# Output-norm tail of the delta-rule chunk: operations limited to the chunk's real width, and the square and the copy of the output reordered

A Trainium2 kernel in raw Bass, reviewed for correctness before it was run.

## The reference

~~~python
import jax, jax.numpy as jnp
from jax import lax
import numpy as np
D_MODEL = 2048
BATCH = 1
SEQ = 512
DEPTH = 1
DEC_BATCH = 1
DEC_SEQ = 32
PAST_LEN = 512
CHUNK = 64
D_MIX = D_MODEL
POOL_WIDTH = D_MIX // 2
POOL_WINDOWS = (2, 4, 8, 16)
POOL_GROUP = POOL_WIDTH // len(POOL_WINDOWS)
POOL_HIST = max(POOL_WINDOWS) - 1
DN_WIDTH = D_MIX - POOL_WIDTH
DN_HEAD_DIM = 128
DN_HEADS = DN_WIDTH // DN_HEAD_DIM
CONV_WIDTH = 4
CONV_HIST = CONV_WIDTH - 1
IN_PROJ = POOL_WIDTH + 3 * DN_WIDTH + 2 * DN_HEADS + DN_WIDTH
N_MEM = 256
MEM_HEADS = 4
MEM_HEAD_DIM = D_MODEL // MEM_HEADS
PEER_HEADS = 8
N_KEYS = 128
N_EXPERTS = N_KEYS * N_KEYS
PEER_QUERY = 256
PEER_HALF = PEER_QUERY // 2
PEER_TOPK = 16
PEER_BLOCK = 128
EPS = 1e-6
kernel_name = "streaming_pool_deltanet_peer_step"
def _rmsnorm(x, g):
    xf = x.astype(jnp.float32)
    y = xf * lax.rsqrt(jnp.mean(xf * xf, axis=-1, keepdims=True) + EPS)
    return (y * g.astype(jnp.float32)).astype(x.dtype)
def _l2norm(x):
    xf = x.astype(jnp.float32)
    return xf * lax.rsqrt(jnp.sum(xf * xf, axis=-1, keepdims=True) + EPS)
def _pool_mixer(u, hist, w_pool, pool_scale, start):
    L = u.shape[1]
    u_ext = jnp.concatenate([hist.astype(u.dtype), u], axis=1)
    cs = jnp.pad(jnp.cumsum(u_ext.astype(jnp.float32), axis=1), ((0, 0), (1, 0), (0, 0)))
    end = cs[:, POOL_HIST + 1:POOL_HIST + 1 + L]
    pos = start + jnp.arange(L, dtype=jnp.int32)
    outs = []
    for gi, w in enumerate(POOL_WINDOWS):
        sl = slice(gi * POOL_GROUP, (gi + 1) * POOL_GROUP)
        wsum = end[..., sl] - cs[:, POOL_HIST + 1 - w:POOL_HIST + 1 - w + L, sl]
        count = jnp.minimum(pos + 1, w).astype(jnp.float32)
        mix = wsum / count[None, :, None] - u[..., sl].astype(jnp.float32)
        outs.append(jnp.einsum('blc,cd->bld', mix.astype(u.dtype), w_pool[gi]))
    out = jnp.concatenate(outs, axis=-1) * pool_scale
    return out, u_ext[:, -POOL_HIST:]
def _short_conv(hist, xin, w):
    L = xin.shape[1]
    ext = jnp.concatenate([hist.astype(xin.dtype), xin], axis=1)
    out = ext[:, 0:L] * w[0]
    for i in range(1, CONV_WIDTH):
        out = out + ext[:, i:i + L] * w[i]
    return jax.nn.silu(out), ext[:, -CONV_HIST:]
def _gated_delta_chunked(q, k, v, g, beta, S0):
    B, L, H, d = q.shape
    n = L // CHUNK
    def to_chunks(t):
        t = t.reshape((B, n, CHUNK, H) + t.shape[3:])
        return jnp.moveaxis(t, 3, 1)
    q, k, v, g, beta = (to_chunks(t) for t in (q, k, v, g, beta))
    gam = jnp.cumsum(g, axis=-1)
    tril = jnp.tril(jnp.ones((CHUNK, CHUNK), bool))
    strict = jnp.tril(jnp.ones((CHUNK, CHUNK), bool), -1)
    decay = jnp.exp(jnp.where(tril, gam[..., :, None] - gam[..., None, :], -jnp.inf))
    kb = k * beta[..., None]
    A = jnp.where(strict, jnp.einsum('bhntd,bhnsd->bhnts', kb, k) * decay, 0.0)
    lhs = A + jnp.eye(CHUNK, dtype=A.dtype)
    rhs = jnp.concatenate([v * beta[..., None], kb * jnp.exp(gam)[..., None]], axis=-1)
    sol = lax.linalg.triangular_solve(lhs, rhs, left_side=True, lower=True)
    u_val, w_k = sol[..., :d], sol[..., d:]
    att = jnp.einsum('bhntd,bhnsd->bhnts', q, k) * decay
    q_dec = q * jnp.exp(gam)[..., None]
    k_dec = k * jnp.exp(gam[..., -1:] - gam)[..., None]
    g_last = jnp.exp(gam[..., -1])
    xs = tuple(jnp.moveaxis(t, 2, 0) for t in (u_val, w_k, att, q_dec, k_dec, g_last))
    def step(S, inp):
        uc, wc, ac, qc, kc, gc = inp
        v_new = uc - jnp.einsum('bhtk,bhkv->bhtv', wc, S)
        o = jnp.einsum('bhtk,bhkv->bhtv', qc, S) + jnp.einsum('bhts,bhsv->bhtv', ac, v_new)
        S = S * gc[..., None, None] + jnp.einsum('bhtk,bhtv->bhkv', kc, v_new)
        return S, o
    S, o = lax.scan(step, S0, xs)
    o = jnp.moveaxis(o, 0, 2).reshape(B, H, L, d)
    return jnp.moveaxis(o, 1, 2), S
def _deltanet_mixer(qkv, a, b, z, conv_hist, S0, conv_w, a_log, dt_bias, norm_dn):
    B, L, _ = qkv.shape
    c, new_conv = _short_conv(conv_hist, qkv, conv_w)
    q, k, v = jnp.split(c, 3, axis=-1)
    shp = (B, L, DN_HEADS, DN_HEAD_DIM)
    q = _l2norm(q.reshape(shp)) * (DN_HEAD_DIM ** -0.5)
    k = _l2norm(k.reshape(shp))
    v = v.reshape(shp).astype(jnp.float32)
    beta = jax.nn.sigmoid(b.astype(jnp.float32))
    g = -jnp.exp(a_log.astype(jnp.float32)) * jax.nn.softplus(a.astype(jnp.float32) + dt_bias.astype(jnp.float32))
    pad = (-L) % CHUNK
    if pad:
        p4 = ((0, 0), (0, pad), (0, 0), (0, 0))
        p3 = ((0, 0), (0, pad), (0, 0))
        q, k, v = jnp.pad(q, p4), jnp.pad(k, p4), jnp.pad(v, p4)
        g, beta = jnp.pad(g, p3), jnp.pad(beta, p3)
    o, S = _gated_delta_chunked(q, k, v, g, beta, S0.astype(jnp.float32))
    o = o[:, :L]
    o = _rmsnorm(o, norm_dn) * jax.nn.silu(z.reshape(shp).astype(jnp.float32))
    return o.reshape(B, L, DN_WIDTH).astype(qkv.dtype), new_conv, S.astype(S0.dtype)
def _mem_kv(mem, norm_mem, w_mk, w_mv):
    B, M, _ = mem.shape
    m = _rmsnorm(mem, norm_mem)
    k = jnp.einsum('bmd,de->bme', m, w_mk).reshape(B, M, MEM_HEADS, MEM_HEAD_DIM)
    v = jnp.einsum('bmd,de->bme', m, w_mv).reshape(B, M, MEM_HEADS, MEM_HEAD_DIM)
    return k, v
def _mem_attend(h, mk, mv, w_mq, w_mo):
    B, L, _ = h.shape
    q = jnp.einsum('bld,de->ble', h, w_mq).reshape(B, L, MEM_HEADS, MEM_HEAD_DIM)
    s = jnp.einsum('blhd,bmhd->bhlm', q, mk).astype(jnp.float32) * (MEM_HEAD_DIM ** -0.5)
    p = jax.nn.softmax(s, axis=-1).astype(mv.dtype)
    o = jnp.einsum('bhlm,bmhd->blhd', p, mv).reshape(B, L, D_MODEL)
    return jnp.einsum('bld,de->ble', o, w_mo)
def _peer(h, w_pq, sub_keys, u_experts, v_experts):
    B, L, D = h.shape
    t = h.reshape(-1, D)
    T = t.shape[0]
    pad = (-T) % PEER_BLOCK
    t = jnp.pad(t, ((0, pad), (0, 0))).reshape(-1, PEER_BLOCK, D)
    def block(xb):
        qh = jnp.einsum('td,de->te', xb, w_pq).reshape(PEER_BLOCK, PEER_HEADS, 2, PEER_HALF)
        s = jnp.einsum('thcd,hckd->thck', qh, sub_keys).astype(jnp.float32)
        sv, si = lax.top_k(s, PEER_TOPK)
        cand = (sv[:, :, 0, :, None] + sv[:, :, 1, None, :]).reshape(PEER_BLOCK, PEER_HEADS, -1)
        cid = (si[:, :, 0, :, None] * N_KEYS + si[:, :, 1, None, :]).reshape(PEER_BLOCK, PEER_HEADS, -1)
        top_s, top_pos = lax.top_k(cand, PEER_TOPK)
        eid = jnp.take_along_axis(cid, top_pos, axis=-1)
        gate = jax.nn.softmax(top_s, axis=-1)
        ue = u_experts[eid]
        act = jax.nn.gelu(jnp.einsum('thkd,td->thk', ue, xb).astype(jnp.float32), approximate=False)
        coef = (gate * act).astype(xb.dtype)
        ve = v_experts[eid]
        return jnp.einsum('thk,thkd->td', coef, ve)
    out = lax.map(block, t).reshape(-1, D)[:T]
    return out.reshape(B, L, D)
def _layer(x, pool_hist, conv_hist, S0, mem_k, mem_v, start, lw):
    (norm_mix, w_in, w_pool, pool_scale, conv_w, a_log, dt_bias, norm_dn, w_out,
     norm_xattn, w_mq, w_mo, norm_ffn, w_pq, sub_keys, u_experts, v_experts) = lw
    h = _rmsnorm(x, norm_mix)
    proj = jnp.einsum('bld,de->ble', h, w_in)
    off = POOL_WIDTH + 3 * DN_WIDTH
    u_pool = proj[..., :POOL_WIDTH]
    qkv = proj[..., POOL_WIDTH:off]
    a = proj[..., off:off + DN_HEADS]
    b = proj[..., off + DN_HEADS:off + 2 * DN_HEADS]
    z = proj[..., off + 2 * DN_HEADS:]
    pool_out, new_pool = _pool_mixer(u_pool, pool_hist, w_pool, pool_scale, start)
    dn_out, new_conv, new_S = _deltanet_mixer(qkv, a, b, z, conv_hist, S0, conv_w, a_log, dt_bias, norm_dn)
    x = x + jnp.einsum('ble,ed->bld', jnp.concatenate([pool_out, dn_out], axis=-1), w_out)
    x = x + _mem_attend(_rmsnorm(x, norm_xattn), mem_k, mem_v, w_mq, w_mo)
    x = x + _peer(_rmsnorm(x, norm_ffn), w_pq, sub_keys, u_experts, v_experts)
    return x, new_pool, new_conv, new_S
def setup_inputs(seed: int = 0) -> dict:
    key = jax.random.key(seed)
    ks = jax.random.split(key, 32)
    f32 = jnp.float32
    def nrm(k, shape, scale):
        return jax.random.normal(k, shape, f32) * scale
    def gain(k, shape):
        return 1.0 + 0.02 * jax.random.normal(k, shape, f32)
    dt = jnp.exp(jax.random.uniform(ks[20], (DEPTH, DN_HEADS), f32, np.log(1e-3), np.log(1e-1)))
    return {
        "x_prompt": nrm(ks[0], (BATCH, SEQ, D_MODEL), 1.0),
        "mem_prompt": nrm(ks[1], (BATCH, N_MEM, D_MODEL), 1.0),
        "x_sample": nrm(ks[2], (DEC_BATCH, DEC_SEQ, D_MODEL), 1.0),
        "cache_pool": nrm(ks[3], (DEPTH, DEC_BATCH, POOL_HIST, POOL_WIDTH), 1.0),
        "cache_conv": nrm(ks[4], (DEPTH, DEC_BATCH, CONV_HIST, 3 * DN_WIDTH), 1.0),
        "state_dn": nrm(ks[5], (DEPTH, DEC_BATCH, DN_HEADS, DN_HEAD_DIM, DN_HEAD_DIM), 0.1),
        "cache_mem_k": nrm(ks[6], (DEPTH, DEC_BATCH, N_MEM, MEM_HEADS, MEM_HEAD_DIM), 1.0),
        "cache_mem_v": nrm(ks[7], (DEPTH, DEC_BATCH, N_MEM, MEM_HEADS, MEM_HEAD_DIM), 1.0),
        "norm_mix": gain(ks[8], (DEPTH, D_MODEL)),
        "w_in": nrm(ks[9], (DEPTH, D_MODEL, IN_PROJ), D_MODEL ** -0.5),
        "w_pool": nrm(ks[10], (DEPTH, len(POOL_WINDOWS), POOL_GROUP, POOL_GROUP), POOL_GROUP ** -0.5),
        "pool_scale": gain(ks[11], (DEPTH, POOL_WIDTH)),
        "conv_w": nrm(ks[12], (DEPTH, CONV_WIDTH, 3 * DN_WIDTH), CONV_WIDTH ** -0.5),
        "a_log": jnp.log(jax.random.uniform(ks[13], (DEPTH, DN_HEADS), f32, 1.0, 16.0)),
        "dt_bias": dt + jnp.log(-jnp.expm1(-dt)),
        "norm_dn": gain(ks[14], (DEPTH, DN_HEAD_DIM)),
        "w_out": nrm(ks[15], (DEPTH, D_MIX, D_MODEL), D_MIX ** -0.5),
        "norm_xattn": gain(ks[16], (DEPTH, D_MODEL)),
        "norm_mem": gain(ks[17], (DEPTH, D_MODEL)),
        "w_mq": nrm(ks[18], (DEPTH, D_MODEL, D_MODEL), D_MODEL ** -0.5),
        "w_mk": nrm(ks[19], (DEPTH, D_MODEL, D_MODEL), D_MODEL ** -0.5),
        "w_mv": nrm(ks[21], (DEPTH, D_MODEL, D_MODEL), D_MODEL ** -0.5),
        "w_mo": nrm(ks[22], (DEPTH, D_MODEL, D_MODEL), D_MODEL ** -0.5),
        "norm_ffn": gain(ks[23], (DEPTH, D_MODEL)),
        "w_pq": nrm(ks[24], (DEPTH, D_MODEL, PEER_HEADS * PEER_QUERY), D_MODEL ** -0.5),
        "sub_keys": nrm(ks[25], (DEPTH, PEER_HEADS, 2, N_KEYS, PEER_HALF), PEER_HALF ** -0.5),
        "u_experts": nrm(ks[26], (DEPTH, N_EXPERTS, D_MODEL), D_MODEL ** -0.5),
        "v_experts": nrm(ks[27], (DEPTH, N_EXPERTS, D_MODEL), PEER_HEADS ** -0.5),
        "norm_final": gain(ks[28], (D_MODEL,)),
    }
def reference(x_prompt, mem_prompt, x_sample, cache_pool, cache_conv, state_dn, cache_mem_k, cache_mem_v,
              norm_mix, w_in, w_pool, pool_scale, conv_w, a_log, dt_bias, norm_dn, w_out,
              norm_xattn, norm_mem, w_mq, w_mk, w_mv, w_mo,
              norm_ffn, w_pq, sub_keys, u_experts, v_experts, norm_final):
    xp, xs = x_prompt, x_sample
    Bp = x_prompt.shape[0]
    pool_p, conv_p, dn_p, mk_p, mv_p = [], [], [], [], []
    pool_s, conv_s, dn_s = [], [], []
    for l in range(DEPTH):
        lw = (norm_mix[l], w_in[l], w_pool[l], pool_scale[l], conv_w[l], a_log[l], dt_bias[l], norm_dn[l],
              w_out[l], norm_xattn[l], w_mq[l], w_mo[l], norm_ffn[l], w_pq[l], sub_keys[l],
              u_experts[l], v_experts[l])
        mk, mv = _mem_kv(mem_prompt, norm_mem[l], w_mk[l], w_mv[l])
        zp = jnp.zeros((Bp, POOL_HIST, POOL_WIDTH), xp.dtype)
        zc = jnp.zeros((Bp, CONV_HIST, 3 * DN_WIDTH), xp.dtype)
        zs = jnp.zeros((Bp, DN_HEADS, DN_HEAD_DIM, DN_HEAD_DIM), xp.dtype)
        xp, np_, nc_, ns_ = _layer(xp, zp, zc, zs, mk, mv, 0, lw)
        pool_p.append(np_); conv_p.append(nc_); dn_p.append(ns_); mk_p.append(mk); mv_p.append(mv)
        xs, np2, nc2, ns2 = _layer(xs, cache_pool[l], cache_conv[l], state_dn[l],
                                   cache_mem_k[l], cache_mem_v[l], PAST_LEN, lw)
        pool_s.append(np2); conv_s.append(nc2); dn_s.append(ns2)
    y_prompt = _rmsnorm(xp, norm_final)
    y_sample = _rmsnorm(xs, norm_final)
    return (y_prompt, y_sample,
            jnp.stack(pool_p), jnp.stack(conv_p), jnp.stack(dn_p), jnp.stack(mk_p), jnp.stack(mv_p),
            jnp.stack(pool_s), jnp.stack(conv_s), jnp.stack(dn_s))
_drawn_inputs = setup_inputs
def setup_inputs(seed=0):
    import zlib
    import numpy as np
    out = dict(_drawn_inputs(seed))
    spreads = {}
    factors = {'pool_scale': 3.142,
     'norm_dn': 3.977,
     'norm_xattn': 8.0,
     'norm_mem': 2.838,
     'norm_final': 7.468,
     'norm_ffn': 6.23}
    for name, (base, spread) in spreads.items():
        noise = np.random.default_rng([zlib.crc32(name.encode()), seed]).standard_normal(out[name].shape)
        drawn = base * np.exp(spread * noise) if base else spread * noise
        out[name] = __import__('jax').numpy.asarray(drawn.astype(out[name].dtype))
    for name, factor in factors.items():
        out[name] = (out[name] * factor).astype(out[name].dtype)
    return out
~~~

## The kernel before

This version passed the check below.

Parts that the change does not touch are left out, as marked.

~~~python
from contextlib import ExitStack
import numpy as np
import concourse.bass as bass
from concourse import mybir
F32 = mybir.dt.float32
F32R = mybir.dt.float32r
U32 = mybir.dt.uint32
ALU = mybir.AluOpType
ACT = mybir.ActivationFunctionType
AX_X = mybir.AxisListType.X
P = 128
D = 2048
KT = D // P
TP, TS = 512, 32
T = TP + TS
HALF = T // 2
NCH = 5
TPAD = NCH * P
M = 256
EPS = 1e-6
HEADS = 8
LEVELS = 7
MH, MHT = 4, 4
MEM_SCALE = float(MHT * P) ** -0.5
TOPK = 16
GRP = 4
NGRP = P // GRP
LOWEST = -3.0e38
PRIME = 1
# ... lines 30 to 41 left out
UNITS = V0 + P
Z_AT, AB_AT, POOL_AT, QKV_AT = (u - Z0 for u in (Z0, AB0, POOL0, QKV0))
MK_AT = OUT0 - Z0
AHEAD = 8
BEHIND = 4
FILL_AT = MK_AT + AHEAD
FILL = 6
TC = 32
V_MIX, V_XATTN, V_MEM, V_FFN, V_FINAL = (16 * i for i in range(5))
V_POOL = 80
V_CONV = V_POOL + 8
V_DN = V_CONV + 96
V_EPS = V_DN + 1
V_ALOG = V_EPS + 1
V_DT = V_ALOG + 8
NV = V_DT + 8
C_ID = 0
C_ONE = C_ID + P
C_CUM = C_ONE + P
C_LEV = C_CUM + P
C_IOTA = C_LEV + LEVELS * P
C_CNT = C_IOTA + P
C_VALID = C_CNT + 64
NC = C_VALID + NCH * HEADS
# ... lines 66 to 92 left out
def build(nc, a):
    es = ExitStack()
    def sem(name):
        return es.enter_context(nc.semaphore(name))
# ... lines 97 to 110 left out
    XR = start
    HR = XR + 4 * KT * T
    RR = HR + 8 * KT * T
    CR = RR + 6 * 4 * KT * P
    WR = -(-(CR + 4 * (NC + NV + 4 * NCH * HEADS) + 256) // 64) * 64
    W_SIZE = nc.sbuf_usable_end - WR
    NR_SIZE = 8 * 4 * T
    NR = (nc.sbuf_usable_end - NR_SIZE) // 64 * 64
    H_SIZE = 8 * KT * T
# ... lines 120 to 141 left out
    pu = es.enter_context(nc.psum_tensor("pu", [P, 2, 2, 512], F32))
    pm = es.enter_context(nc.psum_tensor("pm", [P, 2, 2, 512], F32))
    SLOT = [t[:, s].rearrange("p b n -> p (b n)") for t in (pu, pm) for s in (0, 1)]
# ... lines 145 to 147 left out
    qkv_s = nc.dram_tensor("qkv_s", (24, P, TPAD), F32, kind="Internal").ap()
    q_s = nc.dram_tensor("q_s", (KT, P, TPAD), F32, kind="Internal").ap()
    z_s = nc.dram_tensor("z_s", (P, 8, T), F32, kind="Internal").ap()
    pooled_s = nc.dram_tensor("pooled_s", (P, 8, T), F32, kind="Internal").ap()
    x_s = nc.dram_tensor("x_s", (P, KT, T), F32, kind="Internal").ap()
    h_s = nc.dram_tensor("h_s", (P, P, T), F32, kind="Internal").ap()
    gate_s = nc.dram_tensor("gate_s", (NGRP, P, T * GRP), F32, kind="Internal").ap()
# ... lines 155 to 172 left out
    def split_lo(eng, u, slot, how=None):
        eng.wait_ge(hi_ready, u + 1)
        (how or nc.vector).tensor_tensor(wlo[:, slot], raw[:, slot], whi[:, slot].bitcast(F32), ALU.subtract).then_inc(lo_ready, 1)
    def products(outs, terms, first=True, last=True, before=None, after=None, step=None):
        for n, (wh, wl, xs) in enumerate(terms):
            if before:
# ... lines 179 to 219 left out
    def act_square(act, src, k, s, n, base):
        act.wait_ge(squares_summed, (k - s) + (base + PRIME))
        nc.scalar.activation(squares[:, s, 0:n], row(src, k), ACT.Square).then_inc(squared, 1)
    def sum_squares(eng, k, s, n, base, how=None):
        eng.wait_ge(squared, k + (base + 1))
# ... lines 225 to 235 left out
    with nc.Block() as block:
        @block.sync
        def _(sp):
            sp.dma_start(vecs[:], a["vecs"]).then_inc(vecs_loaded, 16)
            for j in range(4):
                if j % 2 == 0:
# ... lines 242 to 251 left out
    class Norm:
# ... lines 253 to 258 left out
        def act(self, act):
# ... lines 260 to 263 left out
            act.wait_ge(scale_logged, 5)
            nc.scalar.activation(rinv[:, 0:self.n], rinv[:, 0:self.n], ACT.Exp, scale=-0.5).then_inc(scale_ready, 1)
        def dve(self, dve):
            dve.wait_ge(scale_ready, 5)
# ... lines 268 to 280 left out
    CL = 3 + TP + 3 + TS
# ... lines 282 to 286 left out
    PH = 15
    PL = PH + TP + PH + TS
# ... lines 289 to 300 left out
    NG = NCH * HEADS
# ... lines 302 to 307 left out
    with nc.Block() as block:
# ... lines 309 to 316 left out
        def _(pe):
# ... lines 318 to 323 left out
            pe.wait_ge(set_loaded, 16)
            unit_product(pe, Z_AT, 0, before=lambda k: pe.wait_ge(next_lo, k + 1))
            unit_product(pe, Z_AT + 1, 1, before=total)
            with pe.Fori(1, 4) as i:
# ... lines 328 to 331 left out
        def _(act):
# ... lines 333 to 341 left out
            for j in range(4):
                act.wait_ge(x_loaded[j], 16)
                for k in range(4 * j, 4 * j + 4):
                    nc.scalar.activation(xhi[:, k], x[:, k], ACT.Copy, scale=gain(k)).then_inc(next_hi, 1)
                for k in range(4 * j, 4 * j + 4):
                    act_square(act, x, k, k % 2, T, 0)
# ... lines 348 to 353 left out
            act.wait_ge(scale_logged, 1)
            nc.scalar.activation(scale, scale, ACT.Exp, scale=-0.5).then_inc(scale_ready, 1)
            ahead(0, 1)
            gated(0, 0)
# ... lines 358 to 363 left out
        def _(dve):
# ... lines 365 to 367 left out
            def scaled_z(i, s):
                u, slot, _ = unit(Z_AT, i, s)
                finished(dve, u + 1)
                nc.vector.tensor_tensor(in_two(z_in[s]), both(slot), in_two(scale), ALU.mult).then_inc(psum_free, 1)
            split_lo(dve, 0, 0)
            dve.wait_ge(squares_summed, PRIME)
# ... lines 374 to 424 left out
    def act_decays(act):
        act.wait_ge(g_chain, 4)
        nc.scalar.activation(gt[2][:], gt[1][:], ACT.Exp).then_inc(g_act, 1)
        act.wait_ge(g_act, 1)
        nc.scalar.activation(gt[3][:], gt[2][:], ACT.Ln, bias=1.0).then_inc(g_act, 1)
        nc.scalar.activation(gt[5][:, 0:HEADS], vecs[:, V_ALOG:V_ALOG + HEADS], ACT.Exp)
        nc.scalar.activation(beta[:].rearrange("p (c h) -> p c h", c=NCH), ab[:, :, 8:16], ACT.Sigmoid).then_inc(g_act, 1)
    with nc.Block() as block:
# ... lines 433 to 450 left out
        def _(pe):
            unit_product(pe, AB_AT, AB_AT % 2)
            for g in range(5):
                if g < 4:
                    for s in (0, 1):
# ... lines 456 to 462 left out
                        elif (g, s) == (0, 1):
                            pe.wait_ge(decay_ready, 1)
                            nc.tensor.matmul(pm[:, 1, 0, 0:NG], cum, gcol[:], start=True, stop=True).then_inc(decay_summed, 1)
                g -= 1
                if g < 0:
# ... lines 468 to 481 left out
        def _(act):
            split_hi(act, POOL_AT % 2, POOL_AT // 2 + 1, AB_AT)
            for g in range(5):
# ... lines 485 to 495 left out
                for d in (0, 1) if g >= 0 else ():
                    act.wait_ge(mixed, 2 * g + d + 1)
                    scale = vecs[:, V_POOL + 2 * g + d:V_POOL + 2 * g + d + 1]
                    nc.scalar.activation(in_two(cat[:, 2 * g + d]), pm[:, d, :, 0:HALF], ACT.Copy, scale=scale).then_inc(mixed_out, 1)
        @block.vector
        def _(dve):
# ... lines 502 to 510 left out
            for g in range(4):
                for s in (0, 1):
# ... lines 513 to 520 left out
                    nc.vector.tensor_copy(e[:, S0 - PH:S0], phist[:, j])
                    nc.vector.tensor_tensor(e[:, S0:PL], out[:, 1, TP - HALF:HALF], scale[:, TP:T], ALU.mult).then_inc(psum_free, 1)
                    taken(dve, POOL_AT + j)
                    cur = e
# ... lines 525 to 550 left out
    def act_qkv(act, u, slot, i, s):
# ... lines 552 to 554 left out
        nc.scalar.activation(convd[:, s, 0:TP], acc[3][:, 0:TP], ACT.Silu)
        nc.scalar.activation(convd[:, s, TP:T], acc[3][:, TP + 3:TP + 3 + TS], ACT.Silu).then_inc(silu_done, 1)
    def pool_qkv(pool, u, slot, i, s):
        j = 2 * i + s
# ... lines 559 to 593 left out
    MEM_TILES = {18: range(0, 4), 19: range(4, 7), 20: range(7, 10), 21: range(10, 13), 22: range(13, 16), 23: ()}
    k_stored = [primed["k_stored0"], primed["k_stored1"]]
    HALF_WAY = KT // 2
    LAST = 11
    with nc.Block() as block:
# ... lines 599 to 623 left out
        def _(pe):
            def total(k):
                if k == KT // 2:
                    pe.wait_ge(mem_summed, KT + 2)
                    nc.tensor.matmul(pm[:, 0, 0, 0:M], ones, mem_sum[:], start=True, stop=True).then_inc(total_ready, 1)
            with pe.Fori(0, HALF_WAY) as i:
                for s in (0, 1):
# ... lines 631 to 646 left out
        def _(act):
# ... lines 648 to 653 left out
            with act.Fori(0, HALF_WAY) as i:
                for s in (0, 1):
                    project(i, s)
                    act.wait_ge(mem_summed, 2 * i + (s + 1))
                    nc.scalar.activation(mem_squares[:, s], row(mem, 2 * i + s), ACT.Square).then_inc(mem_squared, 1)
            for s in (0, 1):
                project(HALF_WAY, s)
            act.wait_ge(total_ready, 2)
            nc.scalar.activation(mem_scale[:], pm[:, 0, 0, 0:M], ACT.Ln, scale=1.0 / D, bias=vecs[:, V_EPS:V_EPS + 1]).then_inc(scale_logged, 1)
            act.wait_ge(scale_logged, 2)
            nc.scalar.activation(mem_scale[:], mem_scale[:], ACT.Exp, scale=-0.5).then_inc(scale_ready, 1)
            act.wait_ge(cat_parked, 32)
            for i in range(HALF_WAY + 1, LAST + 1):
                for s in (0, 1):
                    project(i, s)
                    for k in MEM_TILES[2 * i + s]:
                        act.wait_ge(mem_scaled, k + 1)
                        nc.scalar.copy(memhi[:, k], mem[:, k]).then_inc(mem_hi, 1)
            for n in range(BEHIND):
                u, s = MK_AT + n, n % 2
                split_hi(act, (u + 1) % 2, (u + 1) // 2 + 1, u)
                finished(act, u + 1)
                act.wait_ge(k_stored[s], 16 * (n // 2) + PRIME)
                nc.scalar.copy(k_out[:, s], pu[:, u % 2, 0, 0:M]).then_inc(psum_free, 1)
        @block.vector
        def _(dve):
            def project(i, s):
# ... lines 681 to 683 left out
                dve_qkv(dve, u, slot, i, s)
            nc.vector.tensor_copy(scale_kept[:], scale).then_inc(scale_copied, 1)
            nc.vector.memset(mem_sum[:], 0.0).then_inc(mem_summed, 2)
            dve.wait_ge(scale_copied, 1)
# ... lines 688 to 696 left out
            for i in range(HALF_WAY + 1, LAST + 1):
                for s in (0, 1):
                    for k in MEM_TILES[2 * i + s]:
                        nc.vector.scalar_tensor_tensor(mem[:, k], mem[:, k], vecs[:, V_MEM + k:V_MEM + k + 1], mem_scale[:], ALU.mult, ALU.mult).then_inc(mem_scaled, 1)
                    project(i, s)
                    for k in MEM_TILES[2 * i + s]:
# ... lines 703 to 713 left out
    S_sample = deltanet(nc, es, sem, region, a, dict(
        s_stored=s_stored,
        HR=HR, H_SIZE=H_SIZE, WR=WR, W_SIZE=W_SIZE, consts=consts, vecs=vecs, gcol=gcol, beta=beta, gcum=gcum, egcum=egcum, cat=cat,
        SLOT=SLOT, qkv_s=qkv_s, ident=ident, ones=ones, cum=cum, primed=primed,
# ... lines 718 to 720 left out
    class Split:
        cat_hi = sem("cat_hi")
        cat_lo = [sem("cat_lo0"), sem("cat_lo1")]
        def sp(self, sp):
            sp.dma_start(a["dn_sample"].rearrange("h p n -> p h n"), S_sample[:]).then_inc(s_stored, 16)
            for j in range(4):
                for s in (0, 1):
# ... lines 728 to 735 left out
        def act(self, act):
            with act.Fori(0, KT) as k:
                nc.scalar.copy(row(xhi, k), row(cat, k)).then_inc(self.cat_hi, 1)
        def lower(self, eng, how, s):
            with eng.Fori(0, KT // 2) as i:
# ... lines 741 to 755 left out
    def residual_and_projection(run, base, gain, split=None, first_head=None, renormalise=False):
# ... lines 757 to 760 left out
        LAST = KT // 2 - 1
# ... lines 762 to 764 left out
        with nc.Block() as block:
# ... lines 766 to 792 left out
            def _(act):
# ... lines 794 to 800 left out
                def upper(k):
                    nc.scalar.activation(xhi[:, k], x[:, k], ACT.Copy, scale=column(k)).then_inc(next_hi, 1)
                if split:
                    split.act(act)
# ... lines 805 to 824 left out
                act.wait_ge(scale_logged, run + 3)
                nc.scalar.activation(rinv[:], rinv[:], ACT.Exp, scale=-0.5).then_inc(scale_ready, 1)
                project(0, 1)
                with act.Fori(1, LAST) as i:
# ... lines 829 to 832 left out
                if renormalise:
                    for k in range(KT):
# ... lines 835 to 838 left out
                        else:
                            finished(act, base2 + KT)
                        nc.scalar.copy(xhi[:, k], normal(k)).then_inc(renormed_hi, 1)
            @block.vector
            def _(dve):
# ... lines 844 to 879 left out
                def rescale(out, k):
                    nc.vector.scalar_tensor_tensor(out, row(x, k), vecs[:, bass.ds(k + gain, 1)], rinv[:], ALU.mult, ALU.mult).then_inc(rescaled, 1)
                with dve.Fori(1, LAST) as i:
                    for s in (0, 1):
# ... lines 884 to 938 left out
    STRETCH = 8
    ROUTED = NCH * STRETCH
    TCH = T // TC
    CHUNK_UNITS = 4
    TABLED = ROUTED + CHUNK_UNITS * TCH
# ... lines 944 to 1082 left out
    ROUTE_LINKS = 23
    QUADS = TC // 4
# ... lines 1085 to 1127 left out
    with nc.Block() as block:
# ... lines 1129 to 1184 left out
        def _(act):
            with act.Fori(0, NCH) as t:
                for m in range(STRETCH):
                    hidden_act(act, 0, STRETCH, t, m)
                    if m == STRETCH - 2:
                        act.wait_ge(less_max, t + 1)
                        nc.scalar.activation(ex[:], v2[:], ACT.Exp).then_inc(exped, 1)
            with act.Fori(0, (P - ROUTED) // 2) as i:
                for m in (0, 1):
# ... lines 1194 to 1213 left out
    VU = KT // 4
# ... lines 1215 to 1228 left out
    def act_coef(act, g, s, q):
        act.wait_ge(coef_ready, g * GRP + (q + 1))
        nc.scalar.copy(chi[s][:, q], coef[:, q]).then_inc(chi_ready, 1)
    def out_slot(d):
        return (pu, pm)[d // 2][:, (1 - d) % 2]
# ... lines 1234 to 1326 left out
def deltanet(nc, es, sem, region, a, m):
    consts, vecs, SLOT, cat, ident, ones, cum = (m[k] for k in ("consts", "vecs", "SLOT", "cat", "ident", "ones", "cum"))
    beta, gcol, gcum, egcum, qkv_s, primed = (m[k] for k in ("beta", "gcol", "gcum", "egcum", "qkv_s", "primed"))
    HP = [HEADS, P]
    HH = HEADS // 2
    pw = region(m["WR"], m["W_SIZE"])
    ph = region(m["HR"], m["H_SIZE"])
    qc, kc, vc = (pw(n, HP) for n in ("qc", "kc", "vc"))
    qn, kn, qdec, grows, egam = (pw(n, HP) for n in ("qn", "kn", "qdec", "grows", "egam"))
    vnat, kdec, resid = (pw(n, HP) for n in ("vnat", "kdec", "resid"))
    S_sample_at = m["WR"] + 11 * 4 * HEADS * P
    S_sample = pw("S_sample", HP)
    v_out = region(S_sample_at, 4 * HEADS * P)("v_out", [2, 512])
    glast, kscale = pw("glast", [HEADS]), pw("kscale", [HEADS])
    dA, dB, A, att, attm = (ph(n, HP) for n in ("dA", "dB", "A", "att", "attm"))
    Tn, Tt, half, vnew, S_prompt, Sd, o, zc = (ph(n, HP) for n in ("Tn", "Tt", "halfp", "vnew", "S_prompt", "Sd", "o", "zc"))
    L = ph("L", HP)
    sq = ph("sq", HP)
    rr = ph("rr", HP)
    heads = [slice(0, HH), slice(HH, HEADS)]
    flat = lambda t, b: t[:, heads[b]].rearrange("p h n -> p (h n)")
    bank = lambda s, b: SLOT[s][:, 512 * b:512 * b + 512]
    psum = lambda s: SLOT[s].rearrange("p (h n) -> p h n", n=P)
    bc_in = lambda ap: ap.unsqueeze(2).broadcast_to([P, HH, P])
    bc_h = lambda ap: ap.unsqueeze(1).broadcast_to([P, HH, P])
    names = ("loaded gamma gam_taken diffs exps sq_q sq_k ssq ssk ln_q ln_k rk normed scores decayed turned "
             "v_turned att_done kdec_done vnat_done level_l level_p level_pc level_x level_t ks resid_done vn vn_copied qdec_done outs sqo sso "
             "ro s_loaded spread chain_d z_loaded cat_back v_first_half").split()
    q = {n: sem("dn_" + n) for n in names}
    s_stored = m["s_stored"]
    load_unit, split_hi, split_lo, finished, products = (m[k] for k in ("load_unit", "split_hi", "split_lo", "finished", "products"))
    lo_ready, psum_free, tiles_done = m["lo_ready"], m["psum_free"], m["tiles_done"]
    whi, wlo, memhi, memlo, k_out = (m[k] for k in ("whi", "wlo", "memhi", "memlo", "k_out"))
    k_stored, v_stored, o_stored = [primed["k_stored0"], primed["k_stored1"]], primed["v_stored"], primed["o_stored"]
    out_s = nc.dram_tensor("out_s", (P, HEADS, TP), F32, kind="Internal").ap()
    sso_read, s_updated, cat_done = primed["sso_read"], primed["s_updated"], primed["cat_done"]
    A_, B_, C_, D_ = range(4)
    def ready(eng, name, c, b):
        eng.wait_ge(q[name], c * 2 + (b + 1))
    def level(eng, name, c, l, b):
        eng.wait_ge(q[name], c * (2 * LEVELS) + (2 * l + b + 1))
    def part(ap, l, side):
        return ap.rearrange("p (m two s) -> p m two s", two=2, s=1 << l)[:, :, side]
# ... lines 1370 to 1381 left out
    def fill_fills(c, p):
        return c * (FILL // 2) + ((FILL_AT + p) // 2 + 1)
    def pe_key(u, slot, bank, steps):
        return products([bank], [(whi[:, slot, k], wlo[:, slot, k], [(memhi[:, k], memlo[:, k])]) for k in steps],
                        first=steps[0] == 0, last=steps[-1] == KT - 1)
# ... lines 1387 to 1409 left out
    def act_key_out(act, u, s, stored):
        finished(act, u + 1)
        act.wait_ge(k_stored[s], 16 * stored + PRIME)
        nc.scalar.copy(k_out[:, s], bank(B_, s)[:, 0:M]).then_inc(psum_free, 1)
    def act_fill(act, c, l):
        if l == 4:
            finished(act, fill_unit(c, 4))
            nc.scalar.copy(v_out[:, 1], bank(B_, 1)).then_inc(psum_free, 2)
        if 1 <= l <= 5:
            act_fill_split(act, c, l + 1)
        if l == 3:
            act.wait_ge(q["v_first_half"], c + 1)
            act.wait_ge(v_stored, 16 * c + PRIME)
            nc.scalar.copy(v_out[:, 0], bank(B_, 0)).then_inc(psum_free, 2)
        if l in (5, 6):
            act_key_out(act, fill_unit(c, l - 1), l - 5, c + AHEAD // 2)
# ... lines 1426 to 1432 left out
    def pe_sum_squares(pe, c, t, squares_of, out):
        for b in (0, 1):
            ready(pe, squares_of, c, b)
            nc.tensor.matmul(bank(C_, b), ones, flat(t, b), start=True, stop=True).then_inc(q[out], 1)
    def pe_gamma(pe, c):
        pe.wait_ge(q["spread"], c + 1)
        for b in (0, 1):
            ready(pe, "ln_k", c, b)
            for h in heads_of(b):
                ins = nc.tensor.matmul(psum(C_)[:, h], grows[:, h], cum, start=True, stop=True)
            ins.then_inc(q["gamma"], 1)
    def pe_ahead(pe, c, l, first=False):
        if l == 3:
            if not first:
                ready(pe, "resid_done", c - 1, 1)
            pe_sum_squares(pe, c, sq, "sq_q", "ssq")
        elif l == 4:
            for b in (0, 1):
                ready(pe, "ln_q", c, b)
            pe_sum_squares(pe, c, rr, "sq_k", "ssk")
        elif l == 5:
            pe_gamma(pe, c)
    def pe_chunk(pe, c, levels, ahead, S):
        pe.wait_ge(s_updated, c * 2 + PRIME)
        for b in (0, 1):
            ready(pe, "normed", c, b)
            for h in heads_of(b):
                nc.tensor.matmul(psum(D_)[:, h], kn[:, h], kn[:, h], start=True, stop=True)
            for h in heads_of(b):
                ins = nc.tensor.matmul(psum(A_)[:, h], kn[:, h], qn[:, h], start=True, stop=True)
            ins.then_inc(q["scores"], 1)
        if ahead:
            pe_fill(pe, c, 0)
        pe.wait_ge(sso_read, c + PRIME)
        for b in (0, 1):
            ready(pe, "exps", c, b)
            for h in heads_of(b):
                ins = nc.tensor.transpose(psum(C_)[:, h], vc[:, h], ident)
            ins.then_inc(q["v_turned"], 1)
        for b in (0, 1):
            ready(pe, "decayed", c, b)
# ... lines 1474 to 1489 left out
        for l in range(1, levels):
# ... lines 1491 to 1503 left out
            for b in (0, 1):
                pe.wait_ge(q["level_pc"], c * (2 * LEVELS - 2) + (2 * l + b - 1))
                for h in heads_of(b):
                    ins = nc.tensor.matmul(joined(h, l, 0), Tn[:, h], part(half[:, h], l, 1), start=True, stop=True)
# ... lines 1508 to 1510 left out
                ins.then_inc(q["level_x"], 1)
        for b in (0, 1):
            ready(pe, "resid_done", c, b)
            level(pe, "level_t", c, levels - 1, b)
            for h in heads_of(b):
                ins = nc.tensor.matmul(psum(D_)[:, h], Tt[:, h], resid[:, h], start=True, stop=True)
            ins.then_inc(q["vn"], 1)
        for b in (0, 1):
            ready(pe, "vn_copied", c, b)
            ready(pe, "qdec_done", c, b)
            for h in heads_of(b):
                nc.tensor.matmul(psum(A_)[:, h], S[:, h], qdec[:, h], start=True, stop=False)
                nc.tensor.matmul(psum(A_)[:, h], vnew[:, h], attm[:, h], start=False, stop=True)
            for h in heads_of(b):
                ins = nc.tensor.matmul(psum(D_)[:, h], kdec[:, h], vnew[:, h], start=True, stop=True)
            ins.then_inc(q["outs"], 1)
        for b in (0, 1):
            ready(pe, "sqo", c, b)
            nc.tensor.matmul(bank(C_, b), ones, flat(sq, b), start=True, stop=True).then_inc(q["sso"], 1)
    eps = vecs[:, V_EPS:V_EPS + 1]
    def act_square(c, src, dst, name):
        for b in (0, 1):
            nc.scalar.activation(flat(dst, b), flat(src, b), ACT.Square).then_inc(q[name], 1)
    def act_ln(act, c, t, sums, name):
        for b in (0, 1):
            ready(act, sums, c, b)
            nc.scalar.activation(flat(t, b), bank(C_, b), ACT.Ln, bias=eps).then_inc(q[name], 1)
    def act_rsqrt(act, c, b):
        ready(act, "ln_q", c, b)
        ready(act, "ln_k", c, b)
        nc.scalar.activation(flat(sq, b), flat(sq, b), ACT.Exp, scale=-0.5)
        nc.scalar.activation(flat(rr, b), flat(rr, b), ACT.Exp, scale=-0.5).then_inc(q["rk"], 1)
    def act_decays(act, c, b):
        ready(act, "diffs", c, b)
        nc.scalar.activation(flat(egam, b), bank(C_, b), ACT.Exp)
        nc.scalar.activation(flat(dA, b), flat(dA, b), ACT.Exp, scale=-1.0)
        nc.scalar.activation(flat(dB, b), flat(dB, b), ACT.Exp)
        nc.scalar.activation(kscale[:, heads[b]], glast[:, heads[b]], ACT.Exp).then_inc(q["exps"], 1)
    def act_ahead(act, c, l, b):
        if (l, b) == (2, 0):
            act.wait_ge(q["loaded"], c * 48 + 48)
            act_square(c, qc, sq, "sq_q")
        elif (l, b) == (2, 1):
            act_square(c, kc, rr, "sq_k")
        elif (l, b) == (3, 1):
            act_ln(act, c, sq, "ssq", "ln_q")
        elif (l, b) == (4, 1):
            act_ln(act, c, rr, "ssk", "ln_k")
        elif l == 5:
            act_rsqrt(act, c, b)
    def act_chunk(act, c, levels, ahead):
        for b in (0, 1):
            ready(act, "v_turned", c, b)
            nc.scalar.copy(flat(vnat, b), bank(C_, b)).then_inc(q["vnat_done"], 1)
        if ahead:
            act_fill_split(act, c, 1)
        for l in range(1, levels):
            for b in (0, 1):
                if (l, b) == (2, 0):
                    act.wait_ge(cat_done, c * 2 + PRIME)
                if ahead:
                    act_ahead(act, c + 1, l, b)
            if ahead:
                act_fill(act, c, l)
        for b in (0, 1):
            ready(act, "vn", c, b)
            nc.scalar.copy(flat(vnew, b), bank(D_, b)).then_inc(q["vn_copied"], 1)
        if ahead:
            for b in (0, 1):
                ready(act, "normed", c + 1, b)
                ready(act, "qdec_done", c, b)
                act_decays(act, c + 1, b)
        act.wait_ge(o_stored, 16 * c + PRIME)
        for b in (0, 1):
            ready(act, "outs", c, b)
            nc.scalar.copy(flat(o, b), bank(A_, b))
            nc.scalar.activation(flat(sq, b), bank(A_, b), ACT.Square).then_inc(q["sqo"], 1)
        for b in (0, 1):
            ready(act, "sso", c, b)
            ins = nc.scalar.activation(flat(rr, b), bank(C_, b), ACT.Ln, scale=1.0 / P, bias=eps)
        ins.then_inc(sso_read, 1)
        act.wait_ge(sso_read, c + (1 + PRIME))
        for b in (0, 1):
            nc.scalar.activation(flat(rr, b), flat(rr, b), ACT.Exp, scale=-0.5).then_inc(q["ro"], 1)
    tt = nc.vector.tensor_tensor
    cols = lambda t, c, b: t[:, bass.ds(c * HEADS + HH * b, HH)]
    def dve_diffs(dve, c, b):
        hs = heads[b]
        ready(dve, "gamma", c, b)
        tt(dA[:, hs], psum(C_)[:, hs], bc_in(cols(gcum, c, b)), ALU.subtract)
        tt(glast[:, hs], psum(C_)[:, hs, P - 1], cols(gcum, c, b), ALU.subtract)
        tt(dB[:, hs], psum(C_)[:, hs], bc_in(cols(gcum, c, b)), ALU.subtract).then_inc(q["gam_taken"], 1)
        ready(dve, "gam_taken", c, b)
        nc.vector.tensor_scalar(flat(dA, b), flat(dA, b), 0.0, None, ALU.max)
        nc.vector.tensor_scalar(flat(dB, b), flat(dB, b), 0.0, None, ALU.min).then_inc(q["diffs"], 1)
    def dve_normalise(dve, c):
        for b in (0, 1):
            ready(dve, "rk", c, b)
            nc.vector.scalar_tensor_tensor(flat(qn, b), flat(qc, b), float(P) ** -0.5, flat(sq, b), ALU.mult, ALU.mult)
            tt(flat(kn, b), flat(kc, b), flat(rr, b), ALU.mult).then_inc(q["normed"], 1)
    def dve_chunk(dve, c, chain, levels, width, ahead, S):
        for b in (0, 1):
# ... lines 1613 to 1615 left out
            ready(dve, "exps", c, b)
            tt(flat(A, b), flat(A, b), flat(dA, b), ALU.mult).then_inc(q["decayed"], 1)
        for b in (0, 1):
            tt(flat(att, b), bank(A_, b), flat(dB, b), ALU.mult).then_inc(q["att_done"], 1)
        for b in (0, 1):
            hs = heads[b]
            ready(dve, "turned", c, b)
            tt(kdec[:, hs], psum(D_)[:, hs], bc_in(kscale[:, hs]), ALU.mult).then_inc(q["kdec_done"], 1)
        for b in (0, 1):
            level(dve, "level_x", c, 0, b)
            tt(Tt[:, heads[b]], bc_h(ident), psum(A_)[:, heads[b]], ALU.subtract).then_inc(q["level_t"], 1)
        if ahead:
            dve_fill_split(dve, c, 1)
        for b in (0, 1):
            tt(Tn[:, heads[b]], bc_h(ident), L[:, heads[b]], ALU.subtract)
        for l in range(1, levels):
            for b in (0, 1):
                dve.wait_ge(q["level_p"], c * (2 * LEVELS - 2) + (2 * l + b - 1))
                tt(half[:, heads[b]], psum(D_)[:, heads[b]], bc_h(consts[:, C_LEV + l * P:C_LEV + (l + 1) * P]), ALU.mult).then_inc(q["level_pc"], 1)
            for b in (0, 1):
                hs = heads[b]
# ... lines 1637 to 1650 left out
                tt(resid[:, hs], resid[:, hs], bc_in(cols(beta, c, b)), ALU.mult).then_inc(q["resid_done"], 1)
                chain.link(tt(Sd[:, hs], S[:, hs], bc_in(egam[:, hs, P - 1]), ALU.mult))
            if l == 3:
                for b in (0, 1):
                    ready(dve, "att_done", c, b)
                    tt(attm[:, heads[b]], att[:, heads[b]], bc_h(cum), ALU.mult)
            if ahead and l == 5:
                dve_diffs(dve, c + 1, 0)
        if ahead:
            for b in (0, 1):
                ready(dve, "qdec_done", c, b)
            dve_normalise(dve, c + 1)
            dve_diffs(dve, c + 1, 1)
        for b in (0, 1):
            ready(dve, "outs", c, b)
            tt(flat(S, b), flat(Sd, b), bank(D_, b), ALU.add).then_inc(s_updated, 1)
        for b in (0, 1):
            ready(dve, "ro", c, b)
            chain.link(nc.vector.scalar_tensor_tensor(flat(o, b), flat(o, b), vecs[:, V_DN:V_DN + 1], flat(rr, b), ALU.mult, ALU.mult))
            hs = heads[b]
            if b == 0:
                dve.wait_ge(q["z_loaded"], 16 * c + 16)
                if not ahead:
                    dve.wait_ge(tiles_done, OUT0 - Z0 + PRIME)
                    for s in (0, 1):
                        dve.wait_ge(k_stored[s], 16 * KT // 2 + PRIME)
            to = o[:, hs] if ahead else cat[:, HEADS + HH * b:HEADS + HH * b + HH, TP:T]
            tt(to, o[:, hs, 0:width], zc[:, hs, 0:width], ALU.mult).then_inc(cat_done, 1)
    def pool_spread(pool, c):
        nc.gpsimd.tensor_tensor(grows[:], ones.unsqueeze(1).broadcast_to([P, HEADS, P]),
                                gcol[:, bass.ds(c * HEADS, HEADS)].unsqueeze(2).broadcast_to([P, HEADS, P]), ALU.mult).then_inc(q["spread"], 1)
    def pool_chunk(pool, c, ahead):
        for b in (0, 1):
            hs = heads[b]
            ready(pool, "decayed", c, b)
            nc.gpsimd.tensor_tensor(L[:, hs], A[:, hs], bc_h(consts[:, C_LEV:C_LEV + P]), ALU.mult).then_inc(q["level_l"], 1)
        pool.wait_ge(q["level_p"], c * (2 * LEVELS - 2) + 4)
        for b in (0, 1):
            nc.gpsimd.tensor_tensor(flat(qdec, b), flat(qn, b), flat(egam, b), ALU.mult).then_inc(q["qdec_done"], 1)
        if ahead:
            ready(pool, "gamma", c, 1)
# ... lines 1692 to 1694 left out
    with nc.Block() as block:
        @block.sync
        def _(sp):
            def load_z(c, width):
                z_s = m["z_s"]
                sp.dma_start(zc[:, :, 0:width], z_s[:, :, bass.ds(c * P, width)]).then_inc(q["z_loaded"], 16)
            def store_key(u, s, index):
                sp.wait_ge(psum_free, u + 3)
                sp.dma_start(a["mkT"][bass.ds(index, 1)].rearrange("k p n -> (k p) n"), k_out[:, s]).then_inc(k_stored[s], 16)
            def chunk(c, last):
# ... lines 1705 to 1716 left out
                if last:
                    sp.wait_ge(v_stored, 16 * sample + PRIME)
                    sp.dma_start(S_sample[:], a["state"].rearrange("h p n -> p h n")).then_inc(q["s_loaded"], 16)
                sp.wait_ge(cat_done, 2 * c + (2 + PRIME))
                sp.dma_start(out_s[:, :, bass.ds(c * P, P)], o[:]).then_inc(o_stored, 16)
# ... lines 1722 to 1733 left out
            for s in (0, 1):
                sp.wait_ge(k_stored[s], 16 * KT // 2 + PRIME)
            sp.wait_ge(o_stored, 16 * sample + PRIME)
            sp.dma_start(cat[:, 0:8], m["pooled_s"]).then_inc(q["cat_back"], 16)
            sp.dma_start(cat[:, 8:16, 0:TP], out_s).then_inc(q["cat_back"], 16)
            sp.wait_ge(s_updated, 2 * sample + PRIME)
            sp.dma_start(a["dn_prompt"].rearrange("h p n -> p h n"), S_prompt[:]).then_inc(s_stored, 16)
            sp.wait_ge(s_stored, 16)
            sp.wait_ge(q["cat_back"], 32)
        @block.tensor
        def _(pe):
            for n in range(BEHIND, AHEAD):
                u = MK_AT + n
                pe.wait_ge(lo_ready, u + 1)
                pe.wait_ge(psum_free, u + 1)
                pe_key(u, u % 2, bank(B_, n % 2)[:, 0:M], range(KT)).then_inc(tiles_done, 1)
                if n > BEHIND:
                    pe_ahead(pe, 0, n - BEHIND + 2, first=True)
            with pe.Fori(0, sample) as c:
                pe_chunk(pe, c, LEVELS, True, S_prompt)
            pe_chunk(pe, sample, sample_levels, False, S_sample)
        @block.scalar
        def _(act):
            for n in range(BEHIND, AHEAD):
                u = MK_AT + n
                split_hi(act, (u + 1) % 2, (u + 1) // 2 + 1, u)
                for b in (0, 1):
                    act_ahead(act, 0, n - BEHIND + 2, b)
                act_key_out(act, u, n % 2, n // 2)
            for b in (0, 1):
                act_decays(act, 0, b)
            with act.Fori(0, sample) as c:
                act_chunk(act, c, LEVELS, True)
            act_chunk(act, sample, sample_levels, False)
        @block.vector
        def _(dve):
            def chunk(c, *rest):
                chain = Chain(dve, q["chain_d"])
                chain.enter(c, 10)
                dve_chunk(dve, c, chain, *rest)
                assert chain.n == 10, chain.n
            nc.vector.memset(S_prompt[:], 0.0)
            dve.wait_ge(q["loaded"], 48)
            for n in range(BEHIND, AHEAD):
                u = MK_AT + n
                split_lo(dve, u + 1, (u + 1) % 2)
            dve_normalise(dve, 0)
            for b in (0, 1):
                dve_diffs(dve, 0, b)
            with dve.Fori(0, sample) as c:
                chunk(c, LEVELS, P, True, S_prompt)
            dve.wait_ge(q["s_loaded"], 16)
# ... lines 1786 to 1793 left out
def attention(nc, sem, region, a, m):
# ... lines 1795 to 1828 left out
    def attend():
        with nc.Block() as block:
# ... lines 1831 to 1894 left out
            def _(act):
# ... lines 1896 to 1902 left out
                for n, (h, t0, w, tiles, kk, vv) in enumerate(jobs):
                    act.wait_ge(q["turned"], n + 1)
                    nc.scalar.copy(pT[:, :, 0:tiles * w], pu[:, 0, :, 0:tiles * w]).then_inc(q["copied"], 1)
                    if n + 1 < len(jobs):
                        exponentials(n + 1)
                    for j in range(MHT):
                        o = n * MHT + j
                        act.wait_ge(q["pv"], o + 1)
                        nc.scalar.copy(xhi[:, MHT * h + j, t0:t0 + tiles * w], pu[:, 1, o % 2, 0:tiles * w]).then_inc(q["out_hi"], 1)
    return first_head, attend
def _tiles(a):
# ... lines 1914 to 1918 left out
def kernel(**inputs):
# ... lines 1920 to 1965 left out
    a = {k: nc.dram_tensor(k, v.shape, F32, kind="ExternalInput").ap() for k, v in ins.items()}
    a.update({k: nc.dram_tensor(k, s, F32, kind="ExternalOutput").ap() for k, s in outs.items()})
# ... lines 1968 to 1978 left out
~~~

## The change

The last chunk of the delta-rule stage holds only the 32 sample tokens, yet the tail that squares, sums, takes the inverse root of and scales the output ran over all 128 columns per head. A `width` argument now reaches `pe_chunk` and `act_chunk`, and the helper `only` limits those operations to the columns in use. In addition, ScalarE squares the output before it copies it to `o`, so that TensorE can start the sum of squares sooner while the copy runs in its shadow.

~~~diff
--- before.py
+++ after.py
@@ -1344,8 +1344,9 @@
     sq = ph("sq", HP)
     rr = ph("rr", HP)
     heads = [slice(0, HH), slice(HH, HEADS)]
     flat = lambda t, b: t[:, heads[b]].rearrange("p h n -> p (h n)")
+    only = lambda t, b, width: t[:, heads[b], 0:width]
     bank = lambda s, b: SLOT[s][:, 512 * b:512 * b + 512]
     psum = lambda s: SLOT[s].rearrange("p (h n) -> p h n", n=P)
     bc_in = lambda ap: ap.unsqueeze(2).broadcast_to([P, HH, P])
     bc_h = lambda ap: ap.unsqueeze(1).broadcast_to([P, HH, P])
@@ -1451,9 +1452,9 @@
                 ready(pe, "ln_q", c, b)
             pe_sum_squares(pe, c, rr, "sq_k", "ssk")
         elif l == 5:
             pe_gamma(pe, c)
-    def pe_chunk(pe, c, levels, ahead, S):
+    def pe_chunk(pe, c, levels, width, ahead, S):
         pe.wait_ge(s_updated, c * 2 + PRIME)
         for b in (0, 1):
             ready(pe, "normed", c, b)
             for h in heads_of(b):
@@ -1525,9 +1526,9 @@
                 ins = nc.tensor.matmul(psum(D_)[:, h], kdec[:, h], vnew[:, h], start=True, stop=True)
             ins.then_inc(q["outs"], 1)
         for b in (0, 1):
             ready(pe, "sqo", c, b)
-            nc.tensor.matmul(bank(C_, b), ones, flat(sq, b), start=True, stop=True).then_inc(q["sso"], 1)
+            nc.tensor.matmul(only(psum(C_), b, width), ones, only(sq, b, width), start=True, stop=True).then_inc(q["sso"], 1)
     eps = vecs[:, V_EPS:V_EPS + 1]
     def act_square(c, src, dst, name):
         for b in (0, 1):
             nc.scalar.activation(flat(dst, b), flat(src, b), ACT.Square).then_inc(q[name], 1)
@@ -1557,9 +1558,9 @@
         elif (l, b) == (4, 1):
             act_ln(act, c, rr, "ssk", "ln_k")
         elif l == 5:
             act_rsqrt(act, c, b)
-    def act_chunk(act, c, levels, ahead):
+    def act_chunk(act, c, levels, width, ahead):
         for b in (0, 1):
             ready(act, "v_turned", c, b)
             nc.scalar.copy(flat(vnat, b), bank(C_, b)).then_inc(q["vnat_done"], 1)
         if ahead:
@@ -1582,17 +1583,17 @@
                 act_decays(act, c + 1, b)
         act.wait_ge(o_stored, 16 * c + PRIME)
         for b in (0, 1):
             ready(act, "outs", c, b)
-            nc.scalar.copy(flat(o, b), bank(A_, b))
-            nc.scalar.activation(flat(sq, b), bank(A_, b), ACT.Square).then_inc(q["sqo"], 1)
+            nc.scalar.activation(only(sq, b, width), only(psum(A_), b, width), ACT.Square).then_inc(q["sqo"], 1)
+            nc.scalar.copy(only(o, b, width), only(psum(A_), b, width))
         for b in (0, 1):
             ready(act, "sso", c, b)
-            ins = nc.scalar.activation(flat(rr, b), bank(C_, b), ACT.Ln, scale=1.0 / P, bias=eps)
+            ins = nc.scalar.activation(only(rr, b, width), only(psum(C_), b, width), ACT.Ln, scale=1.0 / P, bias=eps)
         ins.then_inc(sso_read, 1)
         act.wait_ge(sso_read, c + (1 + PRIME))
         for b in (0, 1):
-            nc.scalar.activation(flat(rr, b), flat(rr, b), ACT.Exp, scale=-0.5).then_inc(q["ro"], 1)
+            nc.scalar.activation(only(rr, b, width), only(rr, b, width), ACT.Exp, scale=-0.5).then_inc(q["ro"], 1)
     tt = nc.vector.tensor_tensor
     cols = lambda t, c, b: t[:, bass.ds(c * HEADS + HH * b, HH)]
     def dve_diffs(dve, c, b):
         hs = heads[b]
@@ -1665,9 +1666,9 @@
             ready(dve, "outs", c, b)
             tt(flat(S, b), flat(Sd, b), bank(D_, b), ALU.add).then_inc(s_updated, 1)
         for b in (0, 1):
             ready(dve, "ro", c, b)
-            chain.link(nc.vector.scalar_tensor_tensor(flat(o, b), flat(o, b), vecs[:, V_DN:V_DN + 1], flat(rr, b), ALU.mult, ALU.mult))
+            chain.link(nc.vector.scalar_tensor_tensor(only(o, b, width), only(o, b, width), vecs[:, V_DN:V_DN + 1], only(rr, b, width), ALU.mult, ALU.mult))
             hs = heads[b]
             if b == 0:
                 dve.wait_ge(q["z_loaded"], 16 * c + 16)
                 if not ahead:
@@ -1749,10 +1750,10 @@
                 pe_key(u, u % 2, bank(B_, n % 2)[:, 0:M], range(KT)).then_inc(tiles_done, 1)
                 if n > BEHIND:
                     pe_ahead(pe, 0, n - BEHIND + 2, first=True)
             with pe.Fori(0, sample) as c:
-                pe_chunk(pe, c, LEVELS, True, S_prompt)
-            pe_chunk(pe, sample, sample_levels, False, S_sample)
+                pe_chunk(pe, c, LEVELS, P, True, S_prompt)
+            pe_chunk(pe, sample, sample_levels, TS, False, S_sample)
         @block.scalar
         def _(act):
             for n in range(BEHIND, AHEAD):
                 u = MK_AT + n
@@ -1762,10 +1763,10 @@
                 act_key_out(act, u, n % 2, n // 2)
             for b in (0, 1):
                 act_decays(act, 0, b)
             with act.Fori(0, sample) as c:
-                act_chunk(act, c, LEVELS, True)
-            act_chunk(act, sample, sample_levels, False)
+                act_chunk(act, c, LEVELS, P, True)
+            act_chunk(act, sample, sample_levels, TS, False)
         @block.vector
         def _(dve):
             def chunk(c, *rest):
                 chain = Chain(dve, q["chain_d"])
~~~

## The check

The check is the build for the chip, then a run in the instruction-level simulator with its race detector on. The run must end, and the outputs must be finite and agree with the reference within bounds. The ways it can end:

A. it passes
B. a data race: two accesses to the same memory (SBUF, PSUM or DRAM) that nothing orders, a PSUM bank conflict among them
C. a semaphore race: a wait that different increments can meet, or an increment or clear that is not ordered with a wait and can change what the wait sees
D. deadlock or hang: instructions wait on each other for ever, whether the build finds the cycle, the simulator stops, or the run times out
E. NaN or inf turns up in an output or on the way
F. wrong values: finite, but they differ from the reference by more than the check allows
G. a read of memory that was never written or still holds another tile's data, or an access out of bounds
H. the build refuses the kernel: no space, an operand or instruction that the hardware rules do not allow, or a check of the builder such as low-precision accumulation
I. the chip stops the program with an error

## The review, before the run

**PSUM slot `A_`: least trusted.** In chunk c, TensorE writes the output into `psum(A_)` and increments `outs`. ScalarE then reads each bank of `A_` twice.

Before the change the copy came first, and the Square that carried `.then_inc(q["sqo"], 1)` was the last read. TensorE's `ready(pe, "sqo", c, b)` therefore also covered the end of all reads of bank b. Now the Square increments `sqo`, and `nc.scalar.copy(only(o, b, width), only(psum(A_), b, width))` reads the same bank after it, with no increment of its own.

TensorE next writes `A_` in chunk c+1: `nc.tensor.matmul(psum(A_)[:, h], kn[:, h], qn[:, h], ...)`. The orderings that could cover the copy are these:
- `s_updated` at 2(c+1)+PRIME comes from VectorE's S update. That update waits for `outs` of chunk c, which is TensorE's own work.
- `normed` of chunk c+1 comes from `dve_normalise(c + 1)`. It waits for `rk`, which ScalarE raises at l == 5, well before the copy.
- `sso_read` at c+1+PRIME would cover the copy, since the Ln that raises it follows the copy in ScalarE's order. In `pe_chunk`, however, this wait stands after the score matmuls.
- ScalarE's own wait on `sso` points the other way: ScalarE waits for TensorE.
- `pe.Fori` shows no barrier between trips; all counts run on with c.

Bank 0 is still safe: its copy precedes the Square of bank 1 on ScalarE, and TensorE waits for that second `sqo`.

Bank 1 is not. Its copy follows the last `sqo`, so nothing orders it before the scores of heads 4 to 7 in the next chunk. This is a write after an unordered read, in the same bank and quadrants, at every boundary between chunks, the step into the sample chunk included.

By time the copy would probably win. One 512-column copy takes about 0.6 µs, while TensorE still has the bank-1 `sso` matmul and the earlier score matmuls to do. That margin is no semaphore edge, so a detector working on ordering should report it. The values would probably come out right.

**`o`.** VectorE reads it after `ro`, whose Exp follows both copies and `sso_read` on ScalarE. Unsignalled ScalarE work covered by a later increment is already used in `act_rsqrt`, so this holds. The wait on `o_stored` still precedes the overwrite.

**`sq` and `rr`.** ScalarE waits for `normed` of c+1 before the tail overwrites `sq`; the last chunk's earlier reader is covered by the previous `sso`. `rr` follows the same chain as before.

**`C_`.** The Ln waits for `sso`, and the next transposes into `C_` wait for `sso_read`. This is unchanged.

**Counts.** `sqo`, `sso` and `ro` still rise by 2 per chunk and `sso_read` by 1. `chain.link` is called as often as before, so the assert of 10 holds. No new deadlock.

**Shapes.** `only` gives [128, 4, width] on both sides. For 128 columns it covers the same 512 elements; for 32 it covers four runs inside one 2 KiB bank. Three-dimensional matmul operands already occur through `part`. The new arguments match all four call sites.

**Uninitialised reads and numerics.** With width 32, the sum reads only `sq` columns just written, the Ln only `C_` columns just written, and the final product already used `0:width`. The matmul has `start=True`. The arithmetic of the used columns is the same.

Chances: A 9%, B 85%, C 1%, D 1%, E 0.5%, F 1%, G 0.5%, H 1.5%, I 0.5%.
Forecast: B

## The result

The version failed with a data race.

~~~text
PsumBankConflict: PSUM bank conflict (core 0): PE WRITE(pu) and the earlier Activation READ(pu) both use PSUM bank 1, partitions 0-31, and nothing orders them: the earlier instruction is Activation instruction #254 and engine PE is only synchronized with Activation instructions through #253. Two engines may not access one 2048-byte PSUM bank within the same 32-partition quadrant at the same time, reads included and whether or not their bytes overlap (here partitions 0-127 on Activation and 0-127 on PE): the bank is one single-ported RAM per partition and the hardware does not arbitrate. On trn2 the NEFF runs to completion and NRT reports TRAINIUM_NC_ERROR_TYPE_PSUM_COLLISION (NRT_EXEC_COMPLETED_WITH_ERR, code 1004), a colliding read can return corrupted data and a colliding Activation or DVE write is mostly dropped; measured for every pairing of a PE write, an Activation read or write and a DVE read or write in one block, clean across quadrants and across banks. Order the two with a semaphore wait, or put them on different banks. (neuron-cc's scheduler fences such pairs, in a pass concourse does not run; Tile serializes the accesses to each PSUM bank.)
Prior Instruction I-5043 : ACT TensorCopy out=[dt.float32@o_3634_set+512:[[1024, 128], [1, 512]]] in=[dt.float32@pu_set+512:[[2048, 128], [1, 512]]] 
Current Instruction I-4072 :  PE Matmult out=[dt.float32@pu_set+512:[[2048, 128], [1, 128]]] in=[dt.float32@qn_3611_set+512:[[1024, 128], [1, 128]], dt.float32@kn_3612_set+512:[[1024, 128], [1, 128]]] start_tensor_calc=True stop_tensor_calc=True tile_size=(128, 128) tile_position=(0, 0) 
~~~

## The repair

A later version passed the same check. Against the failing version:

~~~diff
--- before.py
+++ after.py
@@ -1578,20 +1578,20 @@
             nc.scalar.copy(flat(vnew, b), bank(D_, b)).then_inc(q["vn_copied"], 1)
         if ahead:
             for b in (0, 1):
                 ready(act, "normed", c + 1, b)
                 ready(act, "qdec_done", c, b)
                 act_decays(act, c + 1, b)
         act.wait_ge(o_stored, 16 * c + PRIME)
         for b in (0, 1):
             ready(act, "outs", c, b)
+            nc.scalar.copy(only(o, b, width), only(psum(A_), b, width))
             nc.scalar.activation(only(sq, b, width), only(psum(A_), b, width), ACT.Square).then_inc(q["sqo"], 1)
-            nc.scalar.copy(only(o, b, width), only(psum(A_), b, width))
         for b in (0, 1):
             ready(act, "sso", c, b)
             ins = nc.scalar.activation(only(rr, b, width), only(psum(C_), b, width), ACT.Ln, scale=1.0 / P, bias=eps)
         ins.then_inc(sso_read, 1)
         act.wait_ge(sso_read, c + (1 + PRIME))
         for b in (0, 1):
             nc.scalar.activation(only(rr, b, width), only(rr, b, width), ACT.Exp, scale=-0.5).then_inc(q["ro"], 1)
     tt = nc.vector.tensor_tensor
     cols = lambda t, c, b: t[:, bass.ds(c * HEADS + HH * b, HH)]
~~~

## Why

**The fault.** In `act_chunk` the changed tail runs, for each bank b:

`nc.scalar.activation(only(sq, b, width), only(psum(A_), b, width), ACT.Square).then_inc(q["sqo"], 1)`
`nc.scalar.copy(only(o, b, width), only(psum(A_), b, width))`

Both lines read bank b of `A_`. Only the first raises a semaphore. Before the change the copy came first, so the Square was the last read. TensorE's `ready(pe, "sqo", c, b)` then served two purposes: `sq` is written, and bank b of `A_` is no longer being read. After the swap it serves only the first.

**The order of events.**
- At the end of chunk c, ScalarE issues Square 0, copy 0, Square 1, copy 1.
- TensorE waits for both `sqo` counts, for the two sum-of-squares matmuls. The second count covers everything up to Square 1, copy 0 included. It does not cover copy 1.
- TensorE enters chunk c+1 and waits for `s_updated` and `normed`. The S update waits for `outs`, which is TensorE's own signal. `normed` depends on `rk`, which ScalarE raises at l == 5, ahead of the tail. Neither covers copy 1.
- TensorE writes `nc.tensor.matmul(psum(A_)[:, h], kn[:, h], qn[:, h], start=True, stop=True)`. For b = 1 this starts at head 4.
- `pe.wait_ge(sso_read, c + PRIME)` would cover the copy, because the Ln that raises `sso_read` follows it on ScalarE. It stands after these matmuls.

**The message agrees.** The prior instruction is a ScalarE copy from `pu_set+512` to `o_3634_set+512`, 512 columns: copy 1. Its full width means it is the loop's copy, not the one of the 32-column sample chunk. The current instruction is a matmul into `pu_set+512` with 128 columns, from `qn` and `kn` at +512: 512 / 128 = 4, so head 4, the first score matmul of the second bank. "only synchronized with Activation instructions through #253", with #254 the copy, fits Square 1 being the instruction directly in front of copy 1.

**The repair.** It moves the copy back in front of the Square and changes nothing else. The Square is again the last reader of each bank. The PSUM page states that ScalarE's queue is strict FIFO and that an increment attached to an engine instruction fires on completion. So a TensorE that has seen the second `sqo` knows both copies are done. This is a cure: a real ordering edge stands between the read and the next write. Its cost is that the Square again starts after the copy, so the earlier start of the sum of squares is given up.

**What has nothing to do with it.** The `only` helper, the `width` arguments and the 32-column sample tail stay as they were in the version that passed. They are clear of the fault.

**Not settled.** The message does not say at which chunk boundary the conflict was found. It also does not show whether copy and matmul overlap in time, only that nothing orders them. Another repair might keep the Square first and make TensorE wait for `sso_read` before the score matmuls; this is not run.

## On a chip

The PSUM page measures that a TensorE write and a ScalarE read of one bank and quadrant at the same moment raise PSUM_COLLISION (status 1004) and that the read mostly returns wrong data, which here would put wrong values in `o`. Whether the two would meet in time is not shown: copy 1 needs under a microsecond, and TensorE has the last sum of squares and twelve earlier score-stage matmuls to issue first, so the harm is possible but depends on timing.

## The review in hindsight

The review was right in letter, place and mechanism. The deciding step was to ask what `sqo` had covered besides `sq`: "the Square that carried `.then_inc(q["sqo"], 1)` was the last read". It then went through the waits that could put the copy before TensorE's next write to `A_` (`s_updated`, `normed`, `sso_read`) and showed for each why it does not, in particular that `sso_read` stands after the score matmuls.

It also separated the banks correctly. Bank 0's copy is covered by the second `sqo` and bank 1's is not, and the tool names bank 1. The timing estimate was kept apart from the ordering argument, so a probable win in time did not turn the forecast into a pass. No real flaw is seen in the steps that bear on the result.

## What to carry to other kernels

When two reads of one PSUM bank are reordered, check which of them carries the increment: a semaphore that announces a result often also announces that the source bank is free, and an increment raised before the last read cannot say that. List every wait the next writer of the bank makes before its write, across the loop boundary, and see whether the increment that meets one of them comes after the moved read. A wait that would cover it but stands after the write does not help, and spare time between the two is not an ordering.
